# A change to a kernel

A Trainium2 kernel in raw Bass. Each change is traced through the code before it is run; then its result is given, and at the end why.

## The inputs

From the reference program:

~~~python
D_MODEL = 1024
BATCH = 1
SEQ = 512
DEPTH = 1
HEAD_DIM = 64
ATTN_PAIRS = ((128, 1), (512, 4), (2048, 16))
ATTN_GROUPS = 3
ATTN_HEADS_PER_GROUP = 8
ATTN_BLOCK = 64
ROPE_THETA = 10000.0
RET_HEADS = 8
RET_QK_DIM = 64
RET_V_DIM = 128
RET_CHUNK = 128
MOE_GROUPS = 8
MOE_EXPERTS_PER_GROUP = 8
MOE_N_EXPERTS = MOE_GROUPS * MOE_EXPERTS_PER_GROUP
MOE_TOP_K = 2
MOE_HIDDEN = 512
MOE_BLOCK = 128
NORM_EPS = 1e-6
ATTN_W = ATTN_GROUPS * ATTN_HEADS_PER_GROUP * HEAD_DIM
ATTN_OUT_W = ATTN_HEADS_PER_GROUP * HEAD_DIM
RET_QK_W = RET_HEADS * RET_QK_DIM
RET_V_W = RET_HEADS * RET_V_DIM
IN_SPLIT_POINTS = (ATTN_W, 2 * ATTN_W, 3 * ATTN_W,
                   3 * ATTN_W + RET_QK_W, 3 * ATTN_W + 2 * RET_QK_W,
                   3 * ATTN_W + 2 * RET_QK_W + RET_V_W,
                   3 * ATTN_W + 2 * RET_QK_W + 2 * RET_V_W)
IN_W = IN_SPLIT_POINTS[-1] + 2 * D_MODEL
DEPTH_2 = 2
D_MIX = D_MODEL
MLA_HEADS = 4
MLA_NOPE = 128
MLA_ROPE = 64
MLA_V = 128
def setup_inputs(seed=0):
    out = dict(first_inputs(seed))
    for name, value in second_inputs(seed + 1).items():
        if name != "x":
            out[name + "_2"] = value
    return out
def setup_inputs(seed=0):
    import zlib
    import numpy as np
    out = dict(_drawn_inputs(seed))
    spreads = {}
    factors = {'b_branch_gate': 5.31,
     'ret_gn_w': 2.783,
     'moe_b_group': 6.992,
     'moe_b_expert': 3.96,
     'norm_final_w': 2.682,
     'g_qn_2': 8.0,
     'g_kvn_2': 8.0,
     's_pool_2': 8.0,
     'b_mconv_2': 8.0,
     'b_i_2': 64.0,
     'g_mh_2': 8.0,
     'b_fconv_2': 8.0}
    for name, (base, spread) in spreads.items():
        noise = np.random.default_rng([zlib.crc32(name.encode()), seed]).standard_normal(out[name].shape)
        drawn = base * np.exp(spread * noise) if base else spread * noise
        out[name] = __import__('jax').numpy.asarray(drawn.astype(out[name].dtype))
    for name, factor in factors.items():
        out[name] = (out[name] * factor).astype(out[name].dtype)
    return out
~~~

## The kernel

This version passes the check below. Parts that the changes do not touch are left out, as marked.

~~~python
import numpy as np
import concourse.bass as bass
from concourse import mybir
from contextlib import ExitStack
f32 = mybir.dt.float32
i32 = mybir.dt.int32
ALU = mybir.AluOpType
ACT = mybir.ActivationFunctionType
AX = mybir.AxisListType
P = 128
S = 512
T = S // P
D = 1024
KT = D // P
EPS = 1e-6
# ... lines 16 to 69 left out
STEPS = ([("A", q, g, t) for q in range(4) for g in range(AG) for t in range(T)]
# ... lines 71 to 103 left out
def tile(t, n=P):
    return slice(t * n, (t + 1) * n)
# ... lines 106 to 120 left out
def persistent(arena):
# ... lines 122 to 124 left out
    m.h = sp(T, D)
    m.aT = sp(KT, S)
# ... lines 127 to 129 left out
def mixer_memory(arena):
# ... lines 131 to 138 left out
    m.gnw, m.gate_b, m.half = sp(D), sp(16), sp(1)
# ... lines 140 to 193 left out
def sp_first(sp, A, m, G):
    w_in = A["w_in"][0].rearrange("(k p) n -> p k n", p=P)
    for c in range(NSLOT):
        for src, n, dst in MLOADS[c]:
            sp.dma_start(m.ring[c][:, :, dst:dst + n], w_in[:, :, src:src + n])\
              .then_inc(G[f"w_in{c}"], 16)
def sp_mixer(sp, A, m, G):
    need = Need(sp)
    w_in = A["w_in"][0].rearrange("(k p) n -> p k n", p=P)
    for c, parts in enumerate(MLOADS):
# ... lines 204 to 207 left out
        for src, n, dst in parts:
            sp.dma_start(m.ring[c % NSLOT][:, :, dst:dst + n], w_in[:, :, src:src + n])\
# ... lines 210 to 218 left out
def pe_mixer(nc, pe, m, G, banks):
    need = Need(pe)
    for s in range(NSTEP):
        if s < NPROJ:
            kind, a, b, t = STEPS[s]
# ... lines 224 to 227 left out
            for k in range(KT):
                if kind == "G":
                    ins = pe.matmul(banks[s % 2][:, :], w[:, k, tile(b)], m.aT[:, k, :],
                                    start=(k == 0), stop=(k == KT - 1))
                else:
                    ins = pe.matmul(banks[s % 2][:, 0:CW], m.aT[:, k, tile(t)], w[:, k, :],
# ... lines 234 to 266 left out
        if u and u[0] == "att":
# ... lines 268 to 271 left out
            def turn(i):
# ... lines 273 to 277 left out
            turn(0)
            for i in range(len(chunks)):
                if i + 1 < len(chunks):
                    turn(i + 1)
# ... lines 282 to 303 left out
def act_mixer(nc, act, A, m, G, banks):
    need = Need(act)
    step = Tick(act, G["act_step"])
    for s in range(NSTEP):
        if s < NPROJ:
            kind, a, b, t = STEPS[s]
            bank = banks[s % 2]
            need(G["proj_done"], s + 1)
            if kind in ("A", "R1"):
                need(G["rope_read"], ropes_to(s))
            if kind == "A":
                need(G["pv_done"], 8 * (a - 1))
                act.activation(m.v[a % 2][:, t, b, :], bank[:, 2 * HP2:3 * HP2], ACT.Copy)\
                   .then_inc(G["proj_read"], 1)
            if kind == "R1":
                need(G["ro_done"], 2 * (a - 1))
                act.activation(m.rv[a % 2][:, t, tile(0)], bank[:, 2 * P:3 * P], ACT.Copy)\
                   .then_inc(G["proj_read"], 1)
            if kind == "R2":
                need(G["ry_ready"], 2 * (a - 1))
                act.activation(m.rv[a % 2][:, t, tile(1)], bank[:, 0:P], ACT.Copy)
                act.activation(m.rg[a % 2][:, t, :], bank[:, P:3 * P], ACT.Silu)\
                   .then_inc(G["proj_read"], 1)
            if kind == "G":
                j = 2 * a + b
                need(G["smalls_in"], 32)
                act.activation(m.gates[:, j, :], bank[:, :], ACT.Sigmoid, bias=m.gate_b[:, j:j + 1])\
                   .then_inc(G["proj_read"], 1)
        if s - 1 in ROPES:
            n = ROPES.index(s - 1)
            kind, a, b, t = STEPS[s - 1]
            need(G["t_done"], n + 1)
            src = banks[2][:, 0:2 * P].rearrange("p (i c) -> p i c", i=2)
            if kind == "A":
                need(G["s_done"], 8 * (a - 1))
                dst = m.qk[a % 2][:, b, :, tile(t)]
            else:
                need(G["rs_done"], 8 * (a - 1))
                dst = m.rqk[a % 2][:, :, tile(t)]
            act.activation(dst, src, ACT.Copy).then_inc(G["qk_ready"], 1)
        u = UNITS.get(s - 1)
        if u and u[0] == "att":
# ... lines 346 to 348 left out
            for i, ch in enumerate(att_chunks(u[3])):
                need(G["pt_done"], n0 + i + 1)
                act.activation(m.pt[:, 4 * i * P:(4 * i + len(ch)) * P],
                               banks[6 + (n0 + i) % 2][:, 0:P * len(ch)], ACT.Copy)\
                   .then_inc(G["pt_ready"], 1)
        u = UNITS.get(s)
        if u and u[0] == "att":
# ... lines 356 to 358 left out
            act.activation(m.ssb[a % 2][:, 0:n], m.ssb[a % 2][:, 0:n], ACT.Exp, scale=HD ** -0.5,
                           bias=m.negm[a % 2], accum_out=m.den[a % 2]).then_inc(G["exp_done"], 1)
        u = UNITS.get(s + 1)
        if u and u[0] == "ret":
# ... lines 363 to 365 left out
            for i in range(2):
                act.activation(m.e12[:, i, :], m.tabs[:, i, :], ACT.Exp, scale=m.lg[:, i, r:r + 1])\
                   .then_inc(G["e_ready"], 1)
def dve_mixer(nc, dve, m, G, banks):
# ... lines 370 to 389 left out
    for sn in range(NSTEP):
# ... lines 391 to 404 left out
        if u and u[0] == "att":
# ... lines 406 to 410 left out
            for g in range(AG):
# ... lines 412 to 414 left out
                k = step(dve.tensor_tensor_reduce(
                    out=m.ssb[a % 2][:, at:at + n], in0=banks[3 + g][:, 0:n],
                    in1=m.masks[:, g, c0:c0 + n], scale=1.0, scalar=-3.0e38, op0=ALU.add,
# ... lines 418 to 420 left out
                    in1=m.masks[:, g, c0:c0 + n], scale=1.0, scalar=-3.0e38, op0=ALU.add,
# ... lines 422 to 450 left out
        if u and u[0] == "ret":
# ... lines 452 to 461 left out
                    step(ins)
            ins.then_inc(G["var_ready"], 1)
            step.wait(step.n)
            dve.wait_ge(G["var_ready"], r + 1)
            need(G["rstd_ready"], r + 1)
            need(G["ry_ready"], r)
            for t in range(T):
                ins = dve.tensor_scalar(m.rn[:, t, :], banks[7][:, tile(t)], m.bmv[:, t, 0:1],
                                        m.rstd[:, t:t + 1], ALU.subtract, ALU.mult)
                if t < T - 1:
                    step(ins)
            ins.then_inc(G["rn_ready"], 1)
def pool_mixer(nc, pool, A, m, G):
    need = Need(pool)
    step = Tick(pool, G["pool_step"])
    pool.memset(m.half, -0.5).then_inc(G["pool_step"], 1)
    step.n += 1
    for s in range(NSTEP):
        if s < NPROJ and s in ROPES:
            n = ROPES.index(s)
            need(G["rope_read"], n + 1)
            need(G["t_done"], n - 1)
            pool.tensor_tensor(m.rot[n % 2], m.ra[n % 2].rearrange("p a b c -> p (a b c)"),
                               m.rb[n % 2].rearrange("p a b c -> p (a b c)"), ALU.add)\
                .then_inc(G["rot_ready"], 1)
        u = UNITS.get(s + 1)
        if u and u[0] == "ret":
            r = RET_UNITS.index(u)
            need(G["e_ready"], 2 * (r + 1))
            need(G["sd_ready"], 4 * (r - 1))
            step.wait(step(pool.tensor_tensor(m.dt[r % 2], m.e12[:, 0, :], m.e12[:, 1, :], ALU.mult)))
            pool.tensor_tensor(m.dt[r % 2], m.dt[r % 2], m.tabs[:, 2, :], ALU.add)\
                .then_inc(G["dt_ready"], 1)
        u = UNITS.get(s - 1)
        if u and u[0] == "ret":
            r, (_, hp, k, _) = RET_UNITS.index(u), u
            need(G["var_ready"], r + 1)
            step.wait(step(pool.tensor_scalar(m.rstd, m.bmv[:, :, 1], EPS, None, ALU.add)))
            pool.tensor_tensor(m.rstd, m.rstd, m.half.broadcast_to([P, T]), ALU.pow)\
                .then_inc(G["rstd_ready"], 1)
            need(G["rn_ready"], r + 1)
            need(G["proj_read"], 48 + 8 * (hp + 1))
            need(G["smalls_in"], 32)
            step.wait(step(pool.tensor_tensor(m.rn2, m.rn, m.rg[hp % 2][:, :, tile(k)], ALU.mult)))
            w = m.gnw[:, tile(r)].unsqueeze(1).broadcast_to([P, T, RV])
            pool.tensor_tensor(m.y_ret[:, :, tile(r)], m.rn2, w, ALU.mult).then_inc(G["ry_ready"], 1)
def mixer_block(nc, m, G, banks, A):
    with nc.Block() as block:
        @block.sync
        def _(sp):
            consts = A["consts"]
            cols, _ = const_columns()
            def table(dst, name, sem):
                a, n = cols[name]
                sp.dma_start(dst, consts[:, a:a + n]).then_inc(G[sem], 16)
            for i, name in enumerate(("ret_decay_fwd", "ret_decay_bwd")):
                sp.dma_start(m.decay[:, i, :], A[name][0].partition_broadcast(P)).then_inc(G["tables_in"], 16)
            sp.dma_start(m.trig, consts[:, cols["cos"][0]:cols["cos"][0] + 3 * T * HD // 2])\
              .then_inc(G["tables_in"], 16)
            sp.dma_start(m.tabs.rearrange("p a b -> p (a b)"),
                         consts[:, cols["fwd"][0]:cols["fwd"][0] + 3 * WB]).then_inc(G["tables_in"], 16)
            sp_first(sp, A, m, G)
            sp.dma_start(m.masks.rearrange("p a b -> p (a b)"),
                         consts[:, cols["mask0"][0]:cols["mask0"][0] + 3 * WB]).then_inc(G["mask_in"], 16)
            sp.dma_start(m.gnw, A["ret_gn_w"][0].partition_broadcast(P)).then_inc(G["smalls_in"], 16)
            sp.dma_start(m.gate_b, A["b_branch_gate"][0].rearrange("(a p) -> p a", p=P),
                         allow_slow_non_contiguous=True).then_inc(G["smalls_in"], 16)
            sp_mixer(sp, A, m, G)
        @block.tensor
        def _(pe):
            pe_mixer(nc, pe, m, G, banks)
        @block.scalar
        def _(act):
            act.wait_ge(G["lg_half"], 1)
            act.activation(m.ls[:, 1, :], m.ls[:, 0, :], ACT.Exp).then_inc(G["lg_half"], 1)
            act_mixer(nc, act, A, m, G, banks)
        @block.vector
        def _(dve):
            dve_mixer(nc, dve, m, G, banks)
        @block.gpsimd
# ... lines 542 to 548 stand in the diff
    m.nj = sp(2, D)
    m.nss, m.nrs, m.nt = sp(T), sp(T), sp(T)
    m.nst, m.nmv = sp(T, 12), sp(T, 2)
# ... lines 552 to 561 stand in the diff
            sp.dma_start(m.nw, w.partition_broadcast(P)).then_inc(G["norm_w_in"], 16)
            if b is not None:
                sp.dma_start(m.nb, b.partition_broadcast(P)).then_inc(G["norm_w_in"], 16)
        @block.scalar
        def _(act):
            for t in range(T):
                if kind == "rms":
                    if t >= 2:
# ... lines 570 to 606 stand in the diff
                        dve.bn_stats(m.nst[:, t, 6 * i:6 * i + 6], m.h[:, t, 512 * i:512 * i + 512])\
# ... lines 608 to 637 stand in the diff
                ins.then_inc(G["turned"], 1)
MERGE_SEMS = ["y_turned", "yT_ready", "branch_done", "gated", "mT_ready", "mix_done", "mix_added",
              "x_again"] + [f"merge_in{i}" for i in range(NSLOT)]
def merge_memory(m):
    at = m.rqk_at
    m.yT = Space(m.arena, at)(12, S)
    m.g1 = [Space(m.arena, m.dt_at + 2 * S * i)(2, S) for i in range(2)]
    m.mring = [Space(m.arena, m.ring_at + KT * CW * i)(12, 256) for i in range(NSLOT)]
    m.mT = m.aT
def merge_block(nc, m, G, banks, A):
    merge_memory(m)
    with nc.Block() as block:
        @block.sync
        def _(sp):
            wa = A["w_attn_branch"][0].rearrange("(k p) n -> p k n", p=P)
            wr = A["w_ret_branch"][0].rearrange("(k p) n -> p k n", p=P)
            wo = A["w_out"][0].rearrange("(k p) n -> p k n", p=P)
            for c in range(8):
                if 3 <= c < 7:
                    sp.wait_ge(G["branch_done"], 4 * (c - 3 + 1))
                if c == 7:
                    sp.wait_ge(G["mix_done"], T)
                cs = slice(256 * (c % 4), 256 * (c % 4) + 256)
                if c < 4:
                    sp.dma_start(m.mring[c % 3][:, 0:4, :], wa[:, :, cs]).then_inc(G[f"merge_in{c % 3}"], 16)
                    sp.dma_start(m.mring[c % 3][:, 4:12, :], wr[:, :, cs]).then_inc(G[f"merge_in{c % 3}"], 16)
                else:
                    sp.dma_start(m.mring[c % 3][:, 0:8, :], wo[:, :, cs]).then_inc(G[f"merge_in{c % 3}"], 16)
            sp.dma_start(m.h, A["x"][0].rearrange("(t p) n -> p t n", p=P)).then_inc(G["x_again"], 16)
        def slot_in(c):
            return 16 * sum(2 if i < 4 else 1 for i in range(c % 3, c + 1, 3))
        @block.tensor
        def _(pe):
            for i in range(3 * T):
                t, k = i // 3, i % 3
                if i >= 4:
                    pe.wait_ge(G["yT_ready"], i - 3)
                src = m.y_att[:, t, :] if k == 0 else m.y_ret[:, t, 512 * (k - 1):512 * k]
                for j in range(4):
                    ins = pe.transpose(banks[i % 4][:, tile(j)], src[:, tile(j)], m.ident)
                ins.then_inc(G["y_turned"], 1)
            for j in range(KT):
                c = j // 2
                pe.wait_ge(G[f"merge_in{c % 3}"], slot_in(c))
                pe.wait_ge(G["yT_ready"], 3 * T)
                for i, (k0, k1) in enumerate(((0, 4), (4, 12))):
                    if j >= 2:
                        pe.wait_ge(G["gated"], 2 * (j - 2) + i + 1)
                    for k in range(k0, k1):
                        ins = pe.matmul(banks[2 * (j % 2) + i][:, :], m.mring[c % 3][:, k, tile(j % 2)],
                                        m.yT[:, k, :], start=(k == k0), stop=(k == k1 - 1))
                    ins.then_inc(G["branch_done"], 1)
            for n in range(4 * T):
                c, t = n // T, n % T
                pe.wait_ge(G[f"merge_in{(4 + c) % 3}"], slot_in(4 + c))
                pe.wait_ge(G["mT_ready"], KT)
                if n >= 4:
                    pe.wait_ge(G["mix_added"], n - 3)
                for k in range(KT):
                    ins = pe.matmul(banks[4 + n % 4][:, 0:256], m.mT[:, k, tile(t)],
                                    m.mring[(4 + c) % 3][:, k, :], start=(k == 0), stop=(k == KT - 1))
                ins.then_inc(G["mix_done"], 1)
        @block.scalar
        def _(act):
            for i in range(3 * T):
                t, k = i // 3, i % 3
                act.wait_ge(G["y_turned"], i + 1)
                act.activation(m.yT[:, 4 * k:4 * k + 4, tile(t)],
                               banks[i % 4][:, :].rearrange("p (a c) -> p a c", a=4), ACT.Copy)\
                   .then_inc(G["yT_ready"], 1)
        @block.vector
        def _(dve):
            for j in range(KT):
                for i in range(2):
                    dve.wait_ge(G["branch_done"], 2 * j + i + 1)
                    if j >= 2:
                        dve.wait_ge(G["mT_ready"], j - 1)
                    dve.tensor_tensor(m.g1[j % 2][:, i, :], banks[2 * (j % 2) + i][:, :],
                                      m.gates[:, KT * i + j, :], ALU.mult).then_inc(G["gated"], 1)
            dve.wait_ge(G["x_again"], 16)
# ... lines 718 to 732 left out
FF = 512
# ... lines 734 to 740 left out
def moe_memory(arena):
    m = persistent(arena)
    sp = Space(arena, m.free)
    m.hn = sp(T, D)
# ... lines 745 to 748 left out
    m.before, m.ones = sp(P), sp(P)
# ... lines 750 to 765 left out
    m.G = sp(T, P)
# ... lines 767 to 776 left out
def router_block(nc, m, G, banks, A, eb_dram, y_slots):
    cols, _ = const_columns()
    consts = A["consts"]
    with nc.Block() as block:
        @block.sync
        def _(sp):
            def load(dst, src, slow=False):
                sp.dma_start(dst, src, allow_slow_non_contiguous=True).then_inc(G["rw_in"], 16)
# ... lines 785 to 788 left out
            for dst, name in ((m.iota, "iota"), (m.before, "before"), (m.ones, "ones"), (m.piota, "piota")):
                load(dst, consts[:, cols[name][0]:cols[name][0] + cols[name][1]])
# ... lines 791 to 796 left out
        def _(pe):
            pe.wait_ge(G["rw_in"], 128)
            for t in range(T):
                for k in range(KT):
                    ins = pe.matmul(banks[t][:, 0:NG + NE], m.aT[:, k, tile(t)], m.rw[:, k, :],
# ... lines 802 to 827 left out
        def _(dve):
# ... lines 829 to 850 left out
            step(dve.tensor_tensor(m.r8[0], gl, over(gmax, 8), ALU.subtract))
# ... lines 852 to 862 left out
            do(dve.tensor_tensor(m.r1[2], m2, m1, ALU.subtract))
# ... lines 864 to 888 left out
            do(dve.tensor_tensor(m.e64[3], m.e64[2], m.e64[1], ALU.subtract))
# ... lines 890 to 900 left out
            do(dve.scalar_tensor_tensor(ost, ost, float(MAIN - 1), eid, ALU.add, ALU.subtract))
# ... lines 902 to 915 left out
def moe_block(nc, m, G, banks, A, y_slots):
    w1, w3, w2 = A["moe_w1"][0], A["moe_w3"][0], A["moe_w2"][0]
    NIT = NE // 4
    turned = banks[2][:, :].rearrange("p (f c) -> p f c", f=FF // P)
# ... lines 920 to 928 left out
    with nc.Block() as block:
# ... lines 930 to 1028 left out
        def _(act):
# ... lines 1030 to 1032 left out
            def xt_copy(n):
                for d in range(2):
                    act.wait_ge(G["gather_done"], n + d + 1)
                    act.activation(m.xt[:, 4 * d:4 * d + 4, :],
                                   banks[5 + d][:, :].rearrange("p (a c) -> p a c", a=4), ACT.Copy)\
                       .then_inc(G["xt_ready"], 1)
            xt_copy(0)
            with act.Fori(0, NIT) as i:
                for pr in range(2):
# ... lines 1042 to 1044 left out
                    act.activation(m.ht, turned[:, :, 0:2 * CAP], ACT.Copy)\
# ... lines 1046 to 1053 left out
            with act.If(n > 0):
                with act.Fori(0, n) as j:
                    act.wait_ge(G["ov_gathered"], j + 1)
                    act.activation(m.xt[:, :, 0:CAP],
                                   banks[5][:, 0:KT * CAP].rearrange("p (a c) -> p a c", a=KT), ACT.Copy)\
# ... lines 1059 to 1062 left out
                    act.activation(m.ht[:, :, 0:CAP],
                                   turned[:, :, 0:CAP], ACT.Copy)\
# ... lines 1065 to 1134 left out
L2 = 2
# ... lines 1136 to 1138 left out
XH, XD = 4, 64
DFF = 2816
NJ = DFF // P
ALPHA = (2 * L2) ** 0.25
LN_EPS = 1e-5
# ... lines 1144 to 1147 left out
def layer_memory(arena):
# ... lines 1149 to 1207 left out
    m.mixT = m.aT
# ... lines 1209 to 1229 left out
        self.G, self.eng, self.layer, self.seen = G, eng, layer, {}
# ... lines 1231 to 1280 left out
def layer_mixer_block(nc, m, G, banks, A, l, own_counts):
# ... lines 1282 to 1288 left out
    with nc.Block() as block:
        @block.sync
        def _(sp):
            need = At(G, sp, l)
            w = A["w_in_2"][l].rearrange("(k p) n -> p k n", p=P)
            def load(name, dst, src):
                sp.dma_start(dst, src, allow_slow_non_contiguous=True).then_inc(G[name], 16)
# ... lines 1296 to 1304 left out
            for dst, name in ((m.wp, "w_pool_2"), (m.wmq, "w_mq_2"), (m.wmk, "w_mk_2")):
                load("l_small", dst, A[name][l].rearrange("(a b) c d -> (b c) a d", b=2))
# ... lines 1307 to 1319 left out
        def _(pe):
# ... lines 1321 to 1331 left out
            for t in range(T):
                group(t, [(m.aT[:, k, tile(t)], s0[:, k, 0:QL]) for k in ks],
                      banks[t % 2][:, 0:QL], [("lw_in0", 16)])
            for t in range(T):
                group(4 + t, [(m.aT[:, k, tile(t)], s1[:, k, 0:328]) for k in ks],
                      banks[t % 2][:, 0:328], [("lw_in1", 32)])
            for t in range(T):
                group(8 + t, [(m.aT[:, k, tile(t)], s2[:, k, 0:256]) for k in ks],
                      banks[t % 2][:, 0:256], [("lw_in2", 16)])
            for j in range(2):
                group(12 + j, [(s2[:, k, 256 + P * j:256 + P * j + P], m.aT[:, k, :]) for k in ks],
                      banks[j][:, :])
            for t in range(T):
                group(14 + t, [(m.aT[:, k, tile(t)], s0[:, k, :]) for k in ks],
# ... lines 1346 to 1479 left out
        def _(act):
            need = At(G, act, l)
            for n in range(18):
                bank = banks[n % 2]
                need("l_proj", n + 1)
                if n < 8:
                    t, i = n % 4, n // 4
                    c0, width, lat = ((0, QL, QL), (QL, 328, KL))[i]
                    act.activation(m.raw[:, t, c0:c0 + width], bank[:, 0:width], ACT.Copy)
# ... lines 1489 to 1491 left out
                elif n < 12:
                    act.activation(m.xp[:, n - 8, :], bank[:, 0:256], ACT.Copy).then_inc(G["l_read"], 1)
                elif n < 14:
                    act.activation(m.xq[:, n - 12, 3:], bank[:, :], ACT.Copy).then_inc(G["l_read"], 1)
                else:
                    t = n - 14
                    act.activation(m.vx[:, t, :, 0:XD], bank[:, 0:256].rearrange("p (h d) -> p h d", h=XH),
                                   ACT.Copy)
# ... lines 1500 to 1502 left out
            for pr in range(2):
                need("l_pool", pr + 1)
                act.activation(m.yp[:, pr, :], banks[6 + pr][:, :], ACT.Copy).then_inc(G["l_poolr"], 1)
            need("l_small", LAYER_COUNTS["l_small"])
            for pr in range(2):
                need("l_pw", pr + 1)
                act.activation(m.mixT[:, 4 + pr, :], banks[6 + pr][:, :], ACT.Copy,
                               scale=m.spool[:, pr:pr + 1]).then_inc(G["l_pmix"], 1)
            for n in range(22, 26):
                need("l_proj", n + 1)
                act.activation(m.vt[:, n - 22, :], banks[n % 2][:, :], ACT.Copy).then_inc(G["l_read"], 1)
            for t in range(T):
                need("l_qturn", t + 1)
                act.activation(m.qpT[:, :, tile(t)],
                               banks[4 + t % 2][:, 0:256].rearrange("p (a c) -> p a c", a=2), ACT.Copy)\
                   .then_inc(G["l_qT"], 1)
            for n in range(26, 34):
                need("l_proj", n + 1)
                dst = m.knT[:, n - 26, :] if n < 30 else m.qnT[:, n - 30, :]
                act.activation(dst, banks[n % 2][:, :], ACT.Copy).then_inc(G["l_read"], 1)
# ... lines 1523 to 1525 left out
            for y in range(4):
                need("l_mqk", y + 1)
                act.activation((m.mqT, m.mkT)[y % 2][:, y // 2, :], banks[6 + y % 2][:, :], ACT.Copy,
                               scale=1.0 if y % 2 == 0 else XD ** -0.5).then_inc(G["l_mqkr"], 1)
            need("l_gate", 2)
            act.activation(m.g[11], m.g[10], ACT.Exp, scale=-1.0).then_inc(G["l_gexp"], 1)
            for n in range(17):
                if n >= 1:
# ... lines 1534 to 1536 left out
                    act.activation(m.pt[:, 0:P * (t + 1)], banks[6][:, 0:P * (t + 1)], ACT.Copy)\
                       .then_inc(G["l_ptr"], 1)
                if n < 16:
# ... lines 1540 to 1542 left out
                    act.activation(x, x, ACT.Exp, scale=(MN + RP) ** -0.5, bias=m.negm[n % 2],
# ... lines 1544 to 1546 left out
                    act.activation(x, x, ACT.Exp, scale=-1.0).then_inc(G["l_we"], 1)
            for x in range(8):
                t, k = x % 4, 4 if x < 4 else 2
                need("l_ret", x + 1)
                act.activation(m.mixT[:, 0:4, tile(t)] if x < 4 else m.mixT[:, 6:8, tile(t)],
                               banks[4 + x % 2][:, 0:P * k].rearrange("p (a c) -> p a c", a=k), ACT.Copy)\
                   .then_inc(G["l_retr"], 1)
        @block.gpsimd
        def _(pool):
# ... lines 1556 to 1561 left out
            for i, width in enumerate((QL, KL)):
                need("l_read", 4 * i + 4)
                own.do(pool.tensor_scalar(m.rs1[:, i, :], m.ssq[:, i, :], 1.0 / width, EPS, ALU.mult, ALU.add))
# ... lines 1565 to 1581 left out
            own.do(pool.tensor_scalar(m.st[2], m.st[1], 1.0 / XD, LN_EPS, ALU.mult, ALU.add))
# ... lines 1583 to 1585 left out
        def _(dve):
# ... lines 1587 to 1628 left out
            dve.tensor_tensor(a, gi, b, ALU.subtract).then_inc(G["l_a"], 1)
# ... lines 1630 to 1653 left out
            for n in range(18):
                if n < 16:
# ... lines 1656 to 1660 left out
                    own.do(dve.tensor_tensor_reduce(
                        out=m.ssb[n % 2][:, 0:w], in0=banks[4 + n % 2][:, 0:w], in1=m.causal[:, c0:c0 + w],
                        scale=1.0, scalar=-3.0e38, op0=ALU.add, op1=ALU.max, accum_out=m.mx[n % 2]))
# ... lines 1664 to 1669 left out
                    dve.tensor_scalar(m.wt[n % 2][:, 0:S - P * st], banks[3][:, P * st:],
                                      a[:, st, h:h + 1], 0.0, ALU.subtract, ALU.max)\
# ... lines 1672 to 1703 left out
            own.do(dve.tensor_tensor(m.hm, m.hm, wide(m.st[0]), ALU.subtract))
# ... lines 1705 to 1710 left out
def ffn_loads(A, m, l):
# ... lines 1712 to 1714 left out
    for c in range(17):
# ... lines 1716 to 1720 left out
        else:
            k = 4 * (c - 11)
            n = min(4, NJ - k)
            v = m.slots[s][:, 0:n * D].rearrange("p (k n) -> p k n", k=n)
# ... lines 1725 to 1728 left out
def layer_out_block(nc, m, G, banks, A, l):
    with nc.Block() as block:
        @block.sync
        def _(sp):
            need = At(G, sp, l)
            loads = ffn_loads(A, m, l)
            for c in range(3):
                need("l_out", 4 * c)
                for dst, src in loads[c]:
                    sp.dma_start(dst, src).then_inc(G[f"f_in{(c + 2) % 3}"], 16)
# ... lines 1739 to 1758 left out
def ffn_block(nc, m, G, banks, A, l):
    def slot(c):
        return (c + 2) % 3
    with nc.Block() as block:
        @block.sync
        def _(sp):
            need = At(G, sp, l)
            loads = ffn_loads(A, m, l)
            for c in range(3, 17):
# ... lines 1768 to 1771 left out
                    need("f_down_k", 4 * (p - 11) + 4)
                for dst, src in loads[c]:
                    sp.dma_start(dst, src).then_inc(G[f"f_in{slot(c)}"], 16)
        @block.tensor
        def _(pe):
            need = At(G, pe, l)
            for j in range(NJ):
                c = j // 2
                need(f"f_in{slot(c)}", ffn_in(c))
                w = slot_view(m, slot(c))
                for half, name, free in ((1, "f_g", "f_gcopy"), (0, "f_a", "f_hid")):
                    need(free, j - 1)
                    for k in range(KT):
                        c0 = 256 * half + P * (j % 2)
                        ins = pe.matmul(banks[2 * (j % 2) + half][:, :], w[:, k, c0:c0 + P], m.aT[:, k, :],
                                        start=(k == 0), stop=(k == KT - 1))
                    ins.then_inc(G[name], 1)
            for k in range(NJ):
                c = 11 + k // 4
                need(f"f_in{slot(c)}", ffn_in(c))
                need("f_hid", k + 1)
                v = m.slots[slot(c)].rearrange("p (k n) -> p k n", n=D)
                for t in (2, 3, 0, 1):
                    for half in range(2):
                        if k == 0 and t == 0:
                            need("f_hid", NJ)
                        ins = pe.matmul(banks[2 * t + half][:, :], m.hidT[:, k, tile(t)],
                                        v[:, k % 4, 512 * half:512 * half + 512],
                                        start=(k == 0), stop=(k == NJ - 1))
                        if k == NJ - 1:
                            ins.then_inc(G["f_down"], 1)
                if k < NJ - 1:
                    ins.then_inc(G["f_down_k"], 1)
        @block.scalar
        def _(act):
            need = At(G, act, l)
            for j in range(NJ + 1):
                if j < NJ:
                    need("f_g", j + 1)
                    need("f_conv", j - 1)
                    act.activation(m.gp[j % 2][:, 2:], banks[2 * (j % 2) + 1][:, :], ACT.Copy)\
                       .then_inc(G["f_gcopy"], 1)
                if j:
                    need("f_conv", j)
                    need("f_hid", j - 2)
                    act.activation(m.gs[(j - 1) % 2], m.gconv[(j - 1) % 2], ACT.Silu).then_inc(G["f_silu"], 1)
        @block.gpsimd
        def _(pool):
            for i in range(2):
                ins = pool.memset(m.gp[i][:, 0:2], 0.0)
            ins.then_inc(G["f_zero"], 1)
        @block.vector
        def _(dve):
            need = At(G, dve, l)
            own = Own(dve, G["l_dve"], G["own_counts"])
            need("f_zero", 1)
            for j in range(NJ + 1):
                if j < NJ:
                    gc, gp = m.gconv[j % 2], m.gp[j % 2]
                    need("f_gcopy", j + 1)
                    need("f_silu", j - 1)
                    own.do(dve.tensor_scalar(gc, gp[:, 0:S], m.wf[:, j, 0:1], m.wf[:, j, 3:4], ALU.mult, ALU.add))
                    own.do(dve.scalar_tensor_tensor(gc, gp[:, 1:1 + S], m.wf[:, j, 1:2], gc, ALU.mult, ALU.add))
                    dve.scalar_tensor_tensor(gc, gp[:, 2:2 + S], m.wf[:, j, 2:3], gc, ALU.mult, ALU.add)\
                       .then_inc(G["f_conv"], 1)
                if j:
                    i = j - 1
                    need("f_a", i + 1)
                    need("f_silu", i + 1)
                    dve.tensor_tensor(m.hidT[:, i, :], banks[2 * (i % 2)][:, :], m.gs[i % 2], ALU.mult)\
                       .then_inc(G["f_hid"], 1)
            for n, t, half in [(i, (2, 3, 0, 1)[i // 2], i % 2) for i in range(8)]:
                need("f_down", n + 1)
                x = m.h[:, t, 512 * half:512 * half + 512]
                dve.scalar_tensor_tensor(x, x, ALPHA, banks[2 * t + half][:, :], ALU.mult, ALU.add)\
                   .then_inc(G["f_out"], 1)
INPUTS = None
def program(nc, A, outs, stop=None, start=0):
    ctx = ExitStack()
    with ctx:
# ... lines 1852 to 1858 stand in the diff
            norm_views(m, m.ring_at)
            load_x(nc, m, G, A)
            norm_block(nc, m, G, banks, 0, "rms", m.ns, A["norm_mix_w"][0])
            if stop == "n0":
                return dbg(nc, G, outs, m.aT)
            mixer_block(nc, m, G, banks, A)
            if stop == "mix":
                return dbg(nc, G, outs, m.y_att, m.y_ret)
            merge_block(nc, m, G, banks, A)
            if stop == "merge":
                return dbg(nc, G, outs, m.h)
            give_back(nc, G, own)
        if start <= 1:
            own = take(nc, G, ROUTER_SEMS + MOE_SEMS + COMB_SEMS)
            m = moe_memory(arena)
            norm_views(m, m.norm_at)
            if start == 1:
                load_x(nc, m, G, A)
            eb_dram = nc.dram_tensor("further_experts", (1, MORE), i32, kind="Internal").ap()
            y_slots = nc.dram_tensor("y_slots", ((MAIN + MORE) * 2 * CAP, 512), f32, kind="Internal").ap()
            norm_block(nc, m, G, banks, 1 - start, "rms", m.hn, A["norm_moe_w"][0])
            router_block(nc, m, G, banks, A, eb_dram, y_slots)
            moe_block(nc, m, G, banks, A, y_slots)
            combine_block(nc, m, G, banks, y_slots)
            if stop == "moe":
                return dbg(nc, G, outs, m.h)
            give_back(nc, G, own)
        m = layer_memory(arena)
        norm_views(m, m.norm_at)
        v = 2 - start
        for n in list(LAYER_COUNTS) + STEPS2:
            G[n] = ctx.enter_context(nc.semaphore(n))
        G["own_counts"] = {}
# ... lines 1892 to 1898 stand in the diff
        for l in range(L2):
            layer_mixer_block(nc, m, G, banks, A, l, G["own_counts"])
            if stop == "mx":
                return dbg(nc, G, outs, m.mixT)
            layer_out_block(nc, m, G, banks, A, l)
            norm_block(nc, m, G, banks, v + 1 + 2 * l, "ln", m.h, A["ln1_g_2"][l], A["ln1_b_2"][l],
                       LN_EPS, 1 + 2 * l)
            if stop == "l1":
# ... lines 1907 to 1913 stand in the diff
            @block.sync
            def _(sp):
                sp.dma_start(outs[0][0].rearrange("(t p) n -> p t n", p=P), m.h).then_inc(G["sent"], 16)
                sp.wait_ge(G["sent"], 16)
def take(nc, G, names):
    own = ExitStack()
    for n in names:
        G[n] = own.enter_context(nc.semaphore(n))
    return own, names
def give_back(nc, G, taken):
    own, names = taken
    with nc.Block() as block:
        @block.gpsimd
        def _(pool):
            for n in names:
                pool.sem_clear(G[n])
    own.close()
def load_x(nc, m, G, A):
    with nc.Block() as block:
        @block.sync
        def _(sp):
            sp.dma_start(m.h, A["x"][0].rearrange("(t p) n -> p t n", p=P)).then_inc(G["x_in"], 16)
            sp.dma_start(m.ident, A["consts"][:, 0:P]).then_inc(G["x_in"], 16)
            sp.wait_ge(G["x_in"], 32)
def later_block(nc, m, G, A):
    cols, _ = const_columns()
    at = {}
    n = 0
    for k, x in later_constants().items():
        at[k] = slice(n, n + x.shape[1])
        n += x.shape[1]
    with nc.Block() as block:
        @block.sync
        def _(sp):
            c2 = A["consts2"]
            c = cols["cos"][0]
            for dst, src in ((m.trig, A["consts"][:, c:c + 3 * T * HD // 2]), (m.causal, c2[:, at["causal"]]),
                             (m.upto, c2[:, at["upto"]]), (m.ones, c2[:, at["ones2"]]),
                             (m.band.rearrange("p a b -> p (a b)"), c2[:, at["band"]]),
                             (m.sel.rearrange("p a b -> p (a b)"), c2[:, at["sel"]])):
                sp.dma_start(dst, src).then_inc(G["later_in"], 16)
            sp.wait_ge(G["later_in"], 16 * 6)
def dbg(nc, G, outs, *views):
    with nc.Block() as block:
        @block.sync
        def _(sp):
            n = 0
            for o, v in zip(outs[1:], views):
                fl = v.rearrange("p a b -> p (a b)")
                sp.dma_start(o[:, 0:fl.shape[1]], fl).then_inc(G["dbg"], 16)
                n += 16
            sp.wait_ge(G["dbg"], n)
def host_layout(inputs):
    a = {k: np.ascontiguousarray(v) for k, v in inputs.items()}
    def cols(x):
        n, f = x.shape[1:]
        return np.ascontiguousarray(x.reshape(-1, n, f // P, P).transpose(0, 3, 2, 1))
    a["gain_cols"] = np.concatenate([cols(a["g_qn_2"][:, None])[..., 0], cols(a["g_kvn_2"][:, None])[..., 0]], 2)
    a["gate_bias"] = np.concatenate([a["b_i_2"], a["b_f_2"]], 1)
    a["mconv_cols"] = cols(np.concatenate([a["w_mconv_2"], a["b_mconv_2"][:, None]], 1))
    a["fconv_cols"] = cols(np.concatenate([a["w_fconv_2"], a["b_fconv_2"][:, None]], 1))
    a["s_pool_cols"] = cols(a["s_pool_2"][:, None])[..., 0]
    for k in ("g_qn_2", "g_kvn_2", "b_i_2", "b_f_2", "w_mconv_2", "b_mconv_2", "w_fconv_2", "b_fconv_2", "s_pool_2"):
        del a[k]
    a["consts"] = np.concatenate(list(constants().values()), axis=1)
    a["consts2"] = np.concatenate(list(later_constants().values()), axis=1)
    return a
def kernel(**inputs):
    import concourse.bacc as bacc
    from concourse.bass_utils import run_bass_kernel_spmd
    nc = bacc.Bacc("TRN2", target_bir_lowering=False, num_devices=1)
    a = host_layout(inputs)
    A = {k: nc.dram_tensor("in_" + k, v.shape, f32, kind="ExternalInput").ap() for k, v in a.items()}
    out = nc.dram_tensor("out", (1, S, D), f32, kind="ExternalOutput").ap()
    program(nc, A, [out])
    r = run_bass_kernel_spmd(nc, [{"in_" + k: v for k, v in a.items()}], core_ids=[0])
    return r.results[0]["out"]
~~~

## The check

Each version is built for the chip and then run in the instruction-level simulator with its race detector on. The run must end, and the outputs must be finite and agree with the reference within bounds. A version can fail by a data race, a semaphore race, a deadlock, NaN or inf, wrong values, a read of memory that it has not written, or a refusal by the build. The simulator fills memory that was never written with NaN and refuses most reads of bytes that still belong to an earlier tile.

## Change 1, to the kernel above

~~~diff
--- before.py
+++ after.py
@@ -542,7 +542,7 @@
         def _(pool):
             pool.wait_ge(G["tables_in"], 64)
             pool_mixer(nc, pool, A, m, G)
-NORM_SEMS = ["norm_w_in", "stat_ready", "norm_rstd", "scaled", "norm_out", "turned", "aT_ready", "norm_step", "norm_pool_step"]
+NORM_SEMS = ["norm_w_in", "stat_ready", "norm_eps", "norm_pow", "norm_rstd", "scaled", "norm_half", "norm_out", "norm_far", "turned", "aT_ready", "norm_step", "norm_pool_step"]
 def norm_views(m, at):
     sp = Space(m.arena, at)
     m.nw, m.nb = sp(D), sp(D)
@@ -552,10 +552,14 @@
     m.nhalf = sp(1)
     m.ns = sp(T, D)
     m.after_norm = sp.at
-def norm_block(nc, m, G, banks, v, kind, dst, w, b=None, eps=EPS, nln=0):
+def norm_block(nc, m, G, banks, v, kind, dst, w, b=None, eps=EPS, nln=0, turn=True):
     n_in = G["norm_w_at"]
     ndma = 1 + (b is not None)
     G["norm_w_at"] = n_in + 16 * ndma
+    nt = G["norm_turns"]
+    if turn:
+        G["norm_turns"] += 1
+    d0 = G["dve_at"]
     with nc.Block() as block:
         @block.sync
         def _(sp):
@@ -570,37 +574,34 @@
                         act.wait_ge(G["stat_ready"], T * v + t - 1)
                     act.activation(m.nj[:, t % 2, :], m.h[:, t, :], ACT.Square,
                                    accum_out=m.nss[:, t:t + 1]).then_inc(G["stat_ready"], 1)
-            for i in range(2 * T):
-                act.wait_ge(G["turned"], 2 * T * v + i + 1)
-                act.activation(m.aT[:, 4 * (i % 2):4 * (i % 2) + 4, tile(i // 2)],
-                               banks[i % 4][:, :].rearrange("p (a c) -> p a c", a=4), ACT.Copy)\
-                   .then_inc(G["aT_ready"], 1)
+            if kind == "ln":
+                for t in range(T):
+                    act.wait_ge(G["norm_rstd"], T * nln + t + 1)
+                    act.activation(m.ns[:, t, :], m.h[:, t, :], ACT.Identity, scale=m.nrs[:, t:t + 1],
+                                   bias=m.nt[:, t:t + 1]).then_inc(G["scaled"], 1)
+            if turn:
+                for i in range(2 * T):
+                    act.wait_ge(G["turned"], 2 * T * nt + i + 1)
+                    act.activation(m.aT[:, 4 * (i % 2):4 * (i % 2) + 4, tile(i // 2)],
+                                   banks[i % 4][:, :].rearrange("p (a c) -> p a c", a=4), ACT.Copy)\
+                       .then_inc(G["aT_ready"], 1)
         @block.gpsimd
         def _(pool):
             pool.memset(m.nhalf, -0.5).then_inc(G["norm_pool_step"], 1)
-            n = G["pool_at"] + 1
-            pool.wait_ge(G["norm_pool_step"], n)
-            for t in range(T):
-                pool.wait_ge(G["stat_ready"], T * v + t + 1)
-                if kind == "rms":
-                    ins = pool.tensor_scalar(m.nt[:, t:t + 1], m.nss[:, t:t + 1], 1.0 / D, eps, ALU.mult, ALU.add)
-                else:
-                    ins = pool.tensor_scalar(m.nt[:, t:t + 1], m.nmv[:, t, 1:2], eps, None, ALU.add)
-                ins.then_inc(G["norm_pool_step"], 1)
-                n += 1
-                pool.wait_ge(G["norm_pool_step"], n)
+            pool.wait_ge(G["norm_pool_step"], v + 1)
+            for t in range(T):
+                pool.wait_ge(G["norm_eps"], T * v + t + 1)
                 pool.tensor_tensor(m.nrs[:, t:t + 1], m.nt[:, t:t + 1], m.nhalf, ALU.pow)\
-                    .then_inc(G["norm_rstd"], 1)
+                    .then_inc(G["norm_pow"], 1)
             if kind == "ln":
                 for t in range(T):
-                    pool.wait_ge(G["scaled"], T * nln + t + 1)
+                    pool.wait_ge(G["norm_half"], T * nln + t + 1)
                     pool.wait_ge(G["norm_w_in"], n_in + 16 * ndma)
-                    pool.tensor_tensor(dst[:, t, :], m.ns[:, t, :], m.nb, ALU.add)\
-                        .then_inc(G["norm_out"], 1)
-            G["pool_at"] = n
+                    pool.tensor_tensor(dst[:, t, D // 2:], m.nj[:, t % 2, D // 2:], m.nb[:, D // 2:], ALU.add)\
+                        .then_inc(G["norm_far"], 1)
         @block.vector
         def _(dve):
-            n = G["dve_at"]
+            n = d0
             if kind == "ln":
                 for t in range(T):
                     for i in range(2):
@@ -608,30 +609,51 @@
                            .then_inc(G["norm_step"], 1)
                     n += 2
                 for t in range(T):
-                    dve.wait_ge(G["norm_step"], n - 2 * (T - 1 - t))
+                    dve.wait_ge(G["norm_step"], d0 + 2 * (t + 1))
                     dve.bn_aggr(m.nmv[:, t, :], m.nst[:, t, :]).then_inc(G["stat_ready"], 1)
+                for t in range(T):
+                    dve.wait_ge(G["stat_ready"], T * v + t + 1)
+                    dve.tensor_scalar(m.nt[:, t:t + 1], m.nmv[:, t, 1:2], eps, None, ALU.add)\
+                       .then_inc(G["norm_eps"], 1)
+                for t in range(T):
+                    dve.wait_ge(G["norm_pow"], T * v + t + 1)
+                    dve.scalar_tensor_tensor(m.nt[:, t:t + 1], m.nmv[:, t, 0:1], -1.0, m.nrs[:, t:t + 1],
+                                             ALU.mult, ALU.mult).then_inc(G["norm_rstd"], 1)
+            else:
+                for t in range(T):
+                    dve.wait_ge(G["stat_ready"], T * v + t + 1)
+                    dve.tensor_scalar(m.nt[:, t:t + 1], m.nss[:, t:t + 1], 1.0 / D, eps, ALU.mult, ALU.add)\
+                       .then_inc(G["norm_eps"], 1)
             dve.wait_ge(G["norm_w_in"], n_in + 16 * ndma)
             for t in range(T):
-                dve.wait_ge(G["norm_rstd"], T * v + t + 1)
                 if kind == "rms":
+                    dve.wait_ge(G["norm_pow"], T * v + t + 1)
                     dve.scalar_tensor_tensor(dst[:, t, :], m.h[:, t, :], m.nrs[:, t:t + 1], m.nw,
                                              ALU.mult, ALU.mult).then_inc(G["norm_out"], 1)
                 else:
-                    dve.tensor_scalar(m.nj[:, t % 2, :], m.h[:, t, :], m.nmv[:, t, 0:1],
-                                      m.nrs[:, t:t + 1], ALU.subtract, ALU.mult)\
+                    dve.wait_ge(G["scaled"], T * nln + t + 1)
+                    if t >= 2:
+                        dve.wait_ge(G["norm_far"], T * nln + t - 1)
+                    dve.tensor_tensor(m.nj[:, t % 2, D // 2:], m.ns[:, t, D // 2:], m.nw[:, D // 2:], ALU.mult)\
+                       .then_inc(G["norm_half"], 1)
+                    dve.tensor_tensor(m.nj[:, t % 2, 0:D // 2], m.ns[:, t, 0:D // 2], m.nw[:, 0:D // 2], ALU.mult)\
                        .then_inc(G["norm_step"], 1)
                     n += 1
                     dve.wait_ge(G["norm_step"], n)
-                    dve.tensor_tensor(m.ns[:, t, :], m.nj[:, t % 2, :], m.nw, ALU.mult)\
-                       .then_inc(G["scaled"], 1)
+                    dve.tensor_tensor(dst[:, t, 0:D // 2], m.nj[:, t % 2, 0:D // 2], m.nb[:, 0:D // 2], ALU.add)\
+                       .then_inc(G["norm_out"], 1)
             G["dve_at"] = n
         @block.tensor
         def _(pe):
+            if not turn:
+                return
             for i in range(2 * T):
                 t = i // 2
                 pe.wait_ge(G["norm_out"], T * v + t + 1)
+                if kind == "ln":
+                    pe.wait_ge(G["norm_far"], T * nln + t + 1)
                 if i >= 4:
-                    pe.wait_ge(G["aT_ready"], 2 * T * v + i - 3)
+                    pe.wait_ge(G["aT_ready"], 2 * T * nt + i - 3)
                 for j in range(4):
                     ins = pe.transpose(banks[i % 4][:, tile(j)], dst[:, t, tile(4 * (i % 2) + j)],
                                        m.ident)
@@ -1852,7 +1874,7 @@
         arena = ctx.enter_context(nc.sbuf_tensor("arena", [P, ARENA], f32))
         banks = [ctx.enter_context(nc.psum_tensor(f"bank{i}", [P, 512], f32)) for i in range(8)]
         G = {n: ctx.enter_context(nc.semaphore(n)) for n in NORM_SEMS + ["x_in", "dbg", "later_in", "sent"]}
-        G["norm_w_at"] = G["pool_at"] = G["dve_at"] = 0
+        G["norm_w_at"] = G["norm_turns"] = G["dve_at"] = 0
         if start == 0:
             own = take(nc, G, MIXER_SEMS + MERGE_SEMS)
             m = mixer_memory(arena)
@@ -1892,7 +1914,7 @@
         if start == 2:
             load_x(nc, m, G, A)
         else:
-            norm_block(nc, m, G, banks, v, "rms", m.h, A["norm_final_w"])
+            norm_block(nc, m, G, banks, v, "rms", m.h, A["norm_final_w"], turn=False)
             v += 1
         later_block(nc, m, G, A)
         norm_block(nc, m, G, banks, v, "ln", m.h, A["ln0_g_2"], A["ln0_b_2"], LN_EPS, 0)
@@ -1907,7 +1929,7 @@
                 return dbg(nc, G, outs, m.h, m.ya)
             ffn_block(nc, m, G, banks, A, l)
             norm_block(nc, m, G, banks, v + 2 + 2 * l, "ln", m.h, A["ln2_g_2"][l], A["ln2_b_2"][l],
-                       LN_EPS, 2 + 2 * l)
+                       LN_EPS, 2 + 2 * l, turn=l < L2 - 1)
             if stop == "l2":
                 return dbg(nc, G, outs, m.h)
         with nc.Block() as block:
~~~

### Trace

1. The diff, hunk by hunk.
- `NORM_SEMS` gains `norm_eps`, `norm_pow`, `norm_half` and `norm_far`: 9 names become 13.
- `norm_block` gets `turn`, the counter `G["norm_turns"]` (read as `nt`), and `d0` taken before the block.
- ACT: for "ln", an Identity activation writes `m.ns` from `m.h`, `m.nrs` and `m.nt`. The `m.aT` copies become conditional and count by `nt`.
- Pool: keeps the memset and the pow, and adds `m.nb` on the far half only.
- DVE: takes over var+eps into `m.nt`, forms -mean*rstd in `m.nt`, multiplies by `m.nw` in two halves into `m.nj`, and adds `m.nb` on the near half.
- PE: returns early without `turn`, waits on `norm_far` for "ln", and counts `aT_ready` by `nt`.
- `program`: `pool_at` becomes `norm_turns`. The final rms norm and the last ln2 use `turn=False`.

2. Block numbering. With start=0, v is 0 (mix), 1 (moe), 2 (final), 3 (ln0), then `v + 1 + 2*l` and `v + 2 + 2*l` with v=3, giving 4, 5, 6, 7. `nln` is 0, 1, 2, 3, 4 over the ln blocks. With turns counted, `nt` is 0, 1, 2, 3, 4, 5 for mix, moe, ln0, ln1, ln2, ln1; the final norm and the last ln2 take none. Does any semaphore skip? `turned` and `aT_ready` move 8 per turning block, and both waits use `2 * T * nt`, so ln0 starts at 16, which is what two earlier turns left.

3. Counters per block. `stat_ready`, `norm_eps`, `norm_pow` and `norm_out` each gain 4 in every block, rms or ln, and all are waited with `T * v`. `norm_rstd`, `scaled`, `norm_half` and `norm_far` gain 4 in ln blocks only, and all are waited with `T * nln`. In the old code `norm_rstd` rose in every block; its only remaining wait, `T * nln + t + 1` on ACT, matches the new producer. `norm_out` in an ln block now comes from DVE alone, 4 times.

4. `norm_pool_step`. Pool now adds one per block (the memset) and waits `v + 1`. In block 3 the value is 4 and the wait is 4. The old per-t increments are gone, along with their only printed users, so `pool_at` leaves no stale offset in the printed lines.

5. `norm_step`. In ln, `bn_stats` adds 8; aggregate t waits `d0 + 2 * (t + 1)`, i.e. 2, 4, 6, 8 above `d0`, the same numbers as the old `n - 2 * (T - 1 - t)`. Then n = d0+8, and each near multiply adds 1 and is waited at d0+9 to d0+12. `dve_at` is stored as d0+12. An rms block leaves it unchanged, and it increments nothing there. Consistent.

6. RMS path, removed waits. Pool used to wait on `stat_ready`; now DVE does, `T * v + t + 1`, before reading `m.nss`. Pool then waits `norm_eps` before reading `m.nt`, and DVE waits `norm_pow` before using `m.nrs`. For the final norm `dst` is `m.h`: does DVE overwrite a row that ACT is still squaring? ACT's read of row t ends with `stat_ready`, which DVE has already awaited, and row t+1 is disjoint.

7. LN statistics. `dve.tensor_scalar(m.nt..., m.nmv...)` reads what `bn_aggr` just wrote on the same engine. The Trainium skill's Vector page says a same-engine read after write is unsafe without a semaphore; `dve.wait_ge(G["stat_ready"], T * v + t + 1)` supplies it. The `m.nt` column is then overwritten with -mean*rstd. Could Pool still be reading it for the pow? DVE waits `norm_pow` at t+1, which the pow raises on completion, so neither the overwrite nor the read of `m.nrs` races.

8. ACT Identity. It reads `m.nt` and `m.nrs` after `norm_rstd`; the Pool write of `m.nrs` reaches ACT through `norm_pow`, then DVE, then `norm_rstd`. Per-partition [P,1] scale and bias are legal on ACT by the ScalarE page. The result is h*rstd - mean*rstd, which equals the old (h-mean)*rstd up to rounding. Identity is listed there among the shipped functions.

9. In-place overwrite of `m.h`. DVE writes near columns 0 to 511 of row t, Pool writes columns 512 to 1023. ACT's read of row t ended at `scaled`; DVE awaits `T * nln + t + 1` before its multiplies, and Pool follows through `norm_half`. The `bn_stats` reads precede all of it through `norm_step` and the same chain.

10. `m.nj` ring of two. t=0 fills slot 0, t=1 slot 1. At t=2 DVE rewrites the far half of slot 0: has Pool finished t=0? `if t >= 2: dve.wait_ge(G["norm_far"], T * nln + t - 1)` gives T*nln+1, the increment of Pool's t=0 add. At t=3 it gives +2. The near half is read by the DVE add at t-2 and rewritten by the DVE multiply at t. VectorE is strict FIFO and an unheld instruction may start early, but here the sequencer also waits for the completion of the t-1 multiply, which stands behind that add in the queue. The near read after write closes with `dve.wait_ge(G["norm_step"], n)`.

11. Weights. Pool reads `m.nb` far after its own wait on `n_in + 16 * ndma`; with two DMAs that is the full 32, so neither load can be partial. DVE's wait stands before its loop. `m.nb` and `m.nw` have D columns, so both slices are 512 wide.

12. PE and turning. PE reads both halves of row t; near is ordered by `norm_out`, far by the new `norm_far` wait at `T * nln + t + 1`. Bank i%4 is reused at i=4 after `aT_ready` 2T*nt+1, and at i=7 after +4: copies 0 and 3 respectively.

13. Cycles. DVE does all eps before asking for `norm_pow`; Pool does all pows before `norm_half`; ACT does all four Identity passes before waiting on `turned`. DVE's `norm_far` wait at t=2 needs only Pool's t=0 add, already fed by `norm_half`. No cycle exists.

14. `turn=False`. Without PE and ACT nothing inside the block awaits the last `norm_out` or `norm_far`. Does the next reader see finished rows? After `ffn_block` the printed code reads DVE's `m.h` in `norm_block` with no `f_out` wait, and `give_back` clears compute semaphores in the following block with no wait; the structure makes block exit a completion point for engines. `later_block` lies between as well. `m.aT` from the final norm had no reader before ln0 rewrote it, and after the last ln2 only `m.h` goes out.

15. Space and build. No arena tile is added. Four more semaphores stand against the 256 on the core, of which some are reserved; the exact count in use rests on omitted lists.

16. The riskiest new access is Pool's far-half read of `m.nj` against DVE's rewrite two rows later, closed by the `norm_far` wait with `t - 1`. Next is the completion at block exit when `turn` is false. No fault was found, so the forecast is that the version passes.

Verdict before the run: it passes the check (chance of passing: 88 in 100).

### Result

The version passed the check. It also gave the right result on a Trainium2 chip.

## Why change 1 passed

A near version failed with a semaphore race:

~~~text
SemaphoreRace: DVE (I-6644) increments semaphore 107:norm_out from 27 to 28 and is not ordered after PE (I-6660)'s wait for it >= 26, which can be met by Pool (I-6590) (incremented it to 25) and also by this update: on hardware the wait may pass after either.
~~~

From that version to this one:

~~~diff
--- before.py
+++ after.py
@@ -543,5 +543,5 @@
             pool.wait_ge(G["tables_in"], 64)
             pool_mixer(nc, pool, A, m, G)
-NORM_SEMS = ["norm_w_in", "stat_ready", "norm_eps", "norm_pow", "norm_rstd", "scaled", "norm_half", "norm_out", "turned", "aT_ready", "norm_step", "norm_pool_step"]
+NORM_SEMS = ["norm_w_in", "stat_ready", "norm_eps", "norm_pow", "norm_rstd", "scaled", "norm_half", "norm_out", "norm_far", "turned", "aT_ready", "norm_step", "norm_pool_step"]
 def norm_views(m, at):
     sp = Space(m.arena, at)
@@ -599,5 +599,5 @@
                     pool.wait_ge(G["norm_w_in"], n_in + 16 * ndma)
                     pool.tensor_tensor(dst[:, t, D // 2:], m.nj[:, t % 2, D // 2:], m.nb[:, D // 2:], ALU.add)\
-                        .then_inc(G["norm_out"], 1)
+                        .then_inc(G["norm_far"], 1)
         @block.vector
         def _(dve):
@@ -630,9 +630,9 @@
                     dve.wait_ge(G["norm_pow"], T * v + t + 1)
                     dve.scalar_tensor_tensor(dst[:, t, :], m.h[:, t, :], m.nrs[:, t:t + 1], m.nw,
-                                             ALU.mult, ALU.mult).then_inc(G["norm_out"], 2)
+                                             ALU.mult, ALU.mult).then_inc(G["norm_out"], 1)
                 else:
                     dve.wait_ge(G["scaled"], T * nln + t + 1)
                     if t >= 2:
-                        dve.wait_ge(G["norm_out"], 2 * T * v + 2 * (t - 1))
+                        dve.wait_ge(G["norm_far"], T * nln + t - 1)
                     dve.tensor_tensor(m.nj[:, t % 2, D // 2:], m.ns[:, t, D // 2:], m.nw[:, D // 2:], ALU.mult)\
                        .then_inc(G["norm_half"], 1)
@@ -650,5 +650,7 @@
             for i in range(2 * T):
                 t = i // 2
-                pe.wait_ge(G["norm_out"], 2 * T * v + 2 * (t + 1))
+                pe.wait_ge(G["norm_out"], T * v + t + 1)
+                if kind == "ln":
+                    pe.wait_ge(G["norm_far"], T * nln + t + 1)
                 if i >= 4:
                     pe.wait_ge(G["aT_ready"], 2 * T * nt + i - 3)
~~~

The weakest spot is the split of each "ln" output row: DVE adds `m.nb` to columns 0 to 511 while Pool adds it to 512 to 1023, and PE transposes both. Each engine now has its own count. DVE alone raises `norm_out`, Pool alone `norm_far`, and PE waits for both: `pe.wait_ge(G["norm_out"], T * v + t + 1)` and, for "ln", `pe.wait_ge(G["norm_far"], T * nln + t + 1)`.

The near version let both engines raise `norm_out` and waited for a sum. With v=3 and t=0 its PE threshold is 2*4*3 + 2 = 26, the value in the message, so the block is ln0. DVE's adds for rows 0 and 1 could also make 26 before Pool had finished row 0's far half. The message states the fault: PE's wait can be met by Pool's update and also by a DVE update that is not ordered after the wait. It names DVE (I-6644), PE (I-6660) and Pool (I-6590) but no rows, so the rows are likely only.

DVE's old slot wait had the same weakness: at t=2 it also asked for 26 of the mixed count. Now `dve.wait_ge(G["norm_far"], T * nln + t - 1)` asks for Pool's first add itself before the far half of `m.nj` slot 0 is rewritten.

The trace in hindsight. The forecast was right. Steps 10 and 12 decided it: Pool's own count guards the `m.nj` slot at t=2 (T*nln + 1), and PE waits for both halves. Step 3 had already put `norm_out` on DVE alone in an "ln" block, though it did not name the mixed count as the danger.

One false step: step 14 says "Without PE and ACT nothing inside the block awaits the last `norm_out` or `norm_far`". Only PE returns without `turn`; ACT still runs its Identity passes in the last ln2 and its Square passes in the final norm. What it concludes, that the last increments go unawaited there, still holds.

Block exit as a completion point was inferred; the pass fits it. The semaphore total in step 15 rested on left-out lists, and the build accepted it.

To carry over. When one row's output is split between two engines that nothing orders against each other, check that each reader that waits row by row, with later rows still to come, waits on a separate count per engine, because a threshold on a shared count can be met by one engine running a row ahead.
